# Transformer layer: two attention kinds, output projection and convolved gated feed-forward

A Trainium2 kernel in Tile, and a series of changes to it. Each change is traced through the code, then its result is given.

The kernel builds a list of steps, each with a load, an optional sum of weights, a split into two `F32R` parts, matmuls and an optional follow-up. The main loop issues the load six steps ahead, the sum four ahead and the split two ahead of the matmuls. Generators in `following`, `after` and the head queue are advanced between these and carry the evictions, norms and attention heads. Raw weights live in five `w_raw` slots, their parts in three `w_hi` and three `w_lo` slots, and most projections accumulate in single-buffered PSUM banks. Tile derives the waits from code order; a slot is handed on once every access to its earlier tile is done.

## The inputs

The reference program's inputs, by name, type and shape:

~~~text
x: float32 [1, 256, 2048]
attn_norm: float32 [1, 2048]
w_in: float32 [1, 2048, 6152]
b_forget: float32 [1, 8]
q_norm: float32 [1, 128]
k_norm: float32 [1, 128]
out_norm_fox: float32 [1, 1024]
out_norm_sb: float32 [1, 1024]
w_out: float32 [1, 2048, 2048]
ffn_norm: float32 [1, 2048]
w_up: float32 [1, 2048, 11264]
conv_w: float32 [1, 3, 11264]
conv_b: float32 [1, 11264]
w_down: float32 [1, 5632, 2048]
~~~

## The kernel

This version passes the check below. Parts that the changes do not touch are left out, as marked.

~~~python
from collections import deque
from contextlib import ExitStack
import concourse.bass as bass
import concourse.tile as tile
from concourse import mybir
from concourse._compat import with_exitstack
F32 = mybir.dt.float32
F32R = mybir.dt.float32r
AF = mybir.ActivationFunctionType
ALU = mybir.AluOpType
AX = mybir.AxisListType
P = 128
D = 2048
S = 256
NT = S // P
KT = D // P
HD = 128
NH = 8
WF = NH * HD
IN_COLS = 6 * WF + NH
DFF = 5632
NFT = DFF // P
EPS = 1e-6
BIG = -1.0e30
QSCALE = HD ** -0.5
C_ID, C_TRI, C_ONE = (P * i for i in range(3))
C_ROW = 3 * P
R_A, R_B, R_C, R_01, R_2, R_3, R_H = 0, 1, 2, 3, 4, 5, 6
C_MF = C_ROW + R_H + NH
C_MS, C_NTRI, C_NONE = (C_MF + P * i for i in range(1, 4))
C_COLS = C_MF + 4 * P
LOAD, SUM, SPLIT = 6, 4, 2
STAGGER = 3
FFN_PARTS = [(max(f, 0), f + 8) for f in range(-4, NFT - 4, 8)]
# ... lines 35 to 54 left out
):
# ... lines 56 to 66 left out
    const = ctx.enter_context(tc.tile_pool(name="const", bufs=1))
    small = ctx.enter_context(tc.tile_pool(name="small", bufs=2))
    big = ctx.enter_context(tc.tile_pool(name="big", bufs=1))
    wraw = ctx.enter_context(tc.tile_pool(name="wraw", bufs=5))
    whi = ctx.enter_context(tc.tile_pool(name="whi", bufs=3))
    wlo = ctx.enter_context(tc.tile_pool(name="wlo", bufs=3))
    psb = ctx.enter_context(tc.tile_pool(name="psb", bufs=4, space=bass.MemoryType.PSUM))
    psu_ctx = ExitStack()
    psu = psu_ctx.enter_context(tc.tile_pool(name="psu", bufs=1, space=bass.MemoryType.PSUM))
    psa = None
    def f32(t):
        return t.bitcast(F32)
    NC2 = 2 * NFT
    cs = const.tile([P, C_MF], F32, name="cs")
    prow = const.tile([50, P], F32, name="prow")
    bf = const.tile([P, NH], F32, name="bf")
    pcol = const.tile([P, 50], F32, name="pcol")
    ga = const.tile([P, KT], F32, name="ga")
    gq = const.tile([P, 1], F32, name="gq")
    junk = const.tile([P, 512], F32, name="junk")
    ccol = const.tile([P, 4, NC2], F32, name="ccol")
    R2 = const.tile([P, S], F32, name="R2")
    rstd1 = const.tile([P, NT], F32, name="rstd1")
    nrstd1 = const.tile([P, NT], F32, name="nrstd1")
    hT = big.tile([P, KT, 2, S], F32R, name="hT")
    xp = xf.rearrange("(t p) d -> p t d", p=P)
    def region(name):
        c = ExitStack()
        return c, c.enter_context(tc.tile_pool(name=name, bufs=1, side="right"))
    x_ctx, x_pool = region("xa")
    x2 = x_pool.tile([P, NT, D], F32, name="xa")
    def load_x(k, n, queue=nc.sync):
        queue.dma_start(x2[:, :, k * P : (k + n) * P], xp[:, :, k * P : (k + n) * P])
# ... lines 100 to 106 left out
    def row(i):
        return cs[:, C_ROW + i : C_ROW + i + 1]
    actx = ExitStack()
    late = actx.enter_context(tc.tile_pool(name="late", bufs=1))
    at = actx.enter_context(tc.tile_pool(name="at", bufs=1))
    tmp = actx.enter_context(tc.tile_pool(name="tmp", bufs=2))
    def rows_tile(name, which, dtype=F32):
        return late.tile([P, 512], dtype, name=name, tag=f"rows{which}", bufs=4)
# ... lines 115 to 125 left out
    def rsqrt(out_, ss, scale, n, gap=2):
        a = small.tile([P, n], F32, name="rs_a", tag=f"rs_a{n}")
        y = small.tile([P, n], F32, name="rs_y", tag=f"rs_y{n}")
        u = small.tile([P, n], F32, name="rs_u", tag=f"rs_u{n}")
        dve.tensor_scalar(a, ss, scale, EPS, op0=ALU.mult, op1=ALU.add)
        for _ in range(gap):
            yield
        act.activation(y, a, AF.Ln)
        act.activation(y, y, AF.Exp, scale=-0.5)
        dve.tensor_tensor(u, a, y, op=ALU.mult)
        dve.tensor_tensor(u, u, y, op=ALU.mult)
        dve.tensor_scalar(u, u, -0.5, 1.5, op0=ALU.mult, op1=ALU.add)
        dve.tensor_tensor(out_, y, u, op=ALU.mult)
    def columns(dst, rows, n):
        pp = psb.tile([P, 512], F32, name="pp", tag="t")
        nc.tensor.transpose(pp[:, :n], rows, ident[:n, :n])
        dve.tensor_copy(dst, pp[:, :n])
    def transposed(k):
        ps = psb.tile([P, 2, S], F32, name="ps_x", tag="t")
# ... lines 145 to 158 left out
    def squares(ss, c):
        for t in range(NT):
            act.activation(
                junk, x2[:, t, c * 512 : (c + 1) * 512], AF.Square, accum_out=ss[:, t, c : c + 1]
            )
    def token_factors(rstd, ss):
        ssum = small.tile([P, NT], F32, name="ssum", tag="ssum")
        dve.tensor_reduce(ssum, ss, axis=AX.X, op=ALU.add)
        yield from rsqrt(rstd, ssum, 1.0 / D, NT)
    steps, following, after, waiting, running, others = [], [], [], deque(), [], []
    ready = set()
    hooks = {}
    ticks = [0, -STAGGER]
    turn = [1]
    def new_step(load, sums, prepare, matmuls, follow=None):
        steps.append((load, sums, prepare, matmuls, follow))
    def advance(tasks):
        tasks[:] = [g for g in tasks if next(g, g) is not g]
    def tick():
        ticks[0] += 1
        if waiting and ticks[0] - ticks[1] >= STAGGER:
            running.append(waiting.popleft())
            ticks[1] = ticks[0]
        advance(running)
        advance(others)
    def acc_tile(name):
        nonlocal psa
        if psa is None:
            psu_ctx.close()
            psa = ctx.enter_context(
                tc.tile_pool(name="psa", bufs=1, space=bass.MemoryType.PSUM, reuse_waits="tile")
            )
        turn[0] ^= 1
        return psa.tile([P, 2, 512], F32, name=name, tag=f"acc{turn[0]}")
    def bank_tile(name, slot):
        return psu.tile([P, 512], F32, name=name, tag=f"bank{slot}")
    def load(src):
        raw = wraw.tile([P, 2048], F32, name="w_raw", tag="w_raw")
        a, b = src.shape[1:]
        nc.sync.dma_start(raw[:, : a * b].rearrange("p (a b) -> p a b", a=a), src)
        return raw
    def split(raw, a, b):
        hi = whi.tile([P, 2048], F32R, name="w_hi", tag="w_hi")
        lo = wlo.tile([P, 2048], F32R, name="w_lo", tag="w_lo")
        n = a * b
        act.copy(hi[:, :n], raw[:, :n])
        dve.tensor_tensor(lo[:, :n], raw[:, :n], f32(hi[:, :n]), op=ALU.subtract)
        return (
            hi[:, :n].rearrange("p (a b) -> p a b", a=a),
            lo[:, :n].rearrange("p (a b) -> p a b", a=a),
        )
    def rows_of(w, k0, n, c0, cols):
        return w[k0 * P : (k0 + n) * P, c0 : c0 + cols].rearrange("(k p) c -> p k c", p=P)
    def in_three(accs, parts, n, lhs, starts, stops, cut=None, middle=None):
        hi, lo = parts
        order = [(i, l, hi) for i in range(n) for l in range(2)] + [(i, 0, lo) for i in range(n)]
        for j, (i, l, r) in enumerate(order):
            if middle and 2 * j == len(order):
                middle()
            for t, o in enumerate(accs):
                nc.tensor.matmul(
                    o, lhs(i, l, t), r[:, i, :] if cut is None else r[:, i, cut], start=starts and j == 0,
                    stop=stops and j == 3 * n - 1, skip_group_check=len(accs) == 1 and not starts,
                )
    def middle():
        tick()
    def of_half(h, part, t):
        return h[:, part, t * P : (t + 1) * P]
    def of_tokens(k0):
        return lambda i, part, t: of_half(hT[:, k0 + i], part, t)
    def pieces(w, k0, n, c0, cols, matmuls, follow=None):
        mem = {}
        def loads():
            mem["raw"] = load(rows_of(w, k0, n, c0, cols))
        def prepare():
            mem["parts"] = split(mem["raw"], n, cols)
        new_step(loads, None, prepare, lambda: matmuls(mem["parts"]), follow)
    V0 = 2 * WF
    B0 = 3 * WF + NH
    VC = 344
    oFox = late.tile([P, NH, S], F32, name="oFox")
    oSb = []
    ssq = [late.tile([P, S], F32, name=f"ssq{i}") for i in range(2)]
    identR = at.tile([P, P], F32R, name="identR")
    masksR = at.tile([P, 4 * P], F32R, name="masksR")
    maskS, ntri = masksR[:, P : 2 * P], masksR[:, 2 * P :]
    mask2 = f32(masksR[:, :P]).unsqueeze(1).to_broadcast([P, 2, P])
    lf = at.tile([P, 4, NT, NH], F32, name="lf")[:, 0]
    chi = at.tile([P, S], F32R, name="chi")
    cL = at.tile([P, S], F32R, name="cL")
    cR = at.tile([P, S], F32, name="cR")
    ss1 = const.tile([P, NT, 4], F32, name="ss1")
    ss2 = const.tile([P, NT, 4], F32, name="ss2")
    def heads_tile(name):
        return at.tile([P, 4, S], F32, name=name, tag="qk", bufs=2)
    def open_outputs():
        if not oSb:
            o = at.tile([P, 4, 2, S], F32R, name="oSb", tag="v")
            oSb.extend(o[:, i] for i in range(4))
    started = {"fox": 0, "sb": 0}
    tile_of = {}
    def opening():
# ... lines 261 to 263 left out
        def piece(i):
# ... lines 265 to 285 left out
            def matmuls():
                if i == 0:
                    banks.extend([bank_tile(f"acc_v{t}", 2 * j + t) for t in range(NT)] for j in range(2))
                for j in range(2):
                    in_three(
                        [banks[j][t][:, :VC] for t in range(NT)], mem["parts", i], 2, of_tokens(2 * i),
                        i == 0, i == 7, cut=slice(j * VC, (j + 1) * VC),
                    )
                if i + 2 < 8:
                    tokens_of[i + 2]()
            tokens_of.append(tokens)
            def follow():
                v = tile_of["v"] = at.tile([P, NT, WF], F32, name="vA", tag="v")
# ... lines 299 to 310 left out
    def last_values():
        cell = []
        n_v = WF - 2 * VC
        def piece(kq):
            def matmuls(parts):
                if kq == 0:
                    cell.extend(psb.tile([P, 512], F32, name="acc_v", tag="t") for _ in range(NT))
                in_three([o[:, :VC] for o in cell], parts, 4, of_tokens(4 * kq), kq == 0, kq == 3)
# ... lines 319 to 332 left out
    def gates():
        yield
        la = tmp.tile([P, NT, NH], F32, name="la", tag="la", bufs=1)
# ... lines 336 to 339 left out
        lrep = tmp.tile([P, NT, 16, NH], F32, name="lrep", tag="t1")
# ... lines 341 to 344 left out
        pc = psb.tile([P, 512], F32, name="pc", tag="t")
# ... lines 346 to 351 left out
        clo = tmp.tile([P, S], F32, name="clo", tag="t1")
        dve.tensor_tensor(clo, pc[:, :S], f32(chi), op=ALU.subtract)
        ct = tmp.tile([P, S], F32, name="ct", tag="t1")
# ... lines 355 to 361 left out
    def token_sums():
        raw = wraw.tile([P, 2048], F32, name="h_sum", tag="w_raw")
        h = raw.rearrange("p (k s) -> p k s", k=8)
        dve.tensor_tensor(h, f32(hT[:, :8, 0, :]), f32(hT[:, :8, 1, :]), op=ALU.add)
        yield
        a11, a21, a12, a22 = h[:, :4, :P], h[:, :4, P:], h[:, 4:, :P], h[:, 4:, P:]
        dve.tensor_tensor(a11, a11, a21, op=ALU.subtract)
        dve.tensor_tensor(a21, a21, a22, op=ALU.subtract)
        yield
        dve.scalar_tensor_tensor(a22, a11, -1.0, a22, op0=ALU.mult, op1=ALU.subtract)
        dve.tensor_tensor(a12, a12, a22, op=ALU.add)
        while "x" not in ready:
            yield
        x_ctx.close()
        ctx_s, pool = region("sums")
        s = pool.tile([P, 4096 + 24], F32R, name="sums")[:, :4096].rearrange(
            "p (l n i s) -> p l n i s", l=2, n=2, i=4
        )
        sums_cell.extend((ctx_s, s))
        s2 = s.rearrange("p l n i s -> p l (n i s)")
        act.copy(s2[:, 0], raw)
        yield
        dve.tensor_tensor(s2[:, 1], raw, f32(s2[:, 0]), op=ALU.subtract)
    def of_sums(q):
        n, t = q
        return lambda i, p, _: sums_cell[1][:, p, n, i, t * P : (t + 1) * P]
    def of_raw(kb, t):
        return lambda i, p, _: of_half(hT[:, 4 * kb + i], p, t)
    def unit(c_first, c_second, dst, done):
# ... lines 391 to 394 left out
        turn[0] ^= 1
        def r(t, negative=False):
            return (nrstd1 if negative else rstd1)[:, t : t + 1]
        def product(name, new, lhs, weights, load_=(), sums=None, plus=None, follow=None):
            parts = []
            def loads():
                for key, src in load_:
                    mem[key] = load(src)
                if plus is not None:
                    nc.gpsimd.dma_start(
                        mem[weights].rearrange("p (a b) -> p a b", a=4), plus, accum_op=ALU.add
                    )
            def prepare():
                parts.extend(split(mem[weights], 4, 512))
            def matmuls():
                if new:
                    bank[name] = bank_tile(f"bank_{name}", slots[name])
                in_three([bank[name]], parts, 4, lhs, new, True)
            new_step(loads, sums, prepare, matmuls, follow)
        def plain(n, kq, order, follow=None):
            def matmuls(parts):
                for m, (t, name) in enumerate(order):
                    if m:
                        middle()
                    if name not in bank:
                        bank[name] = bank_tile(f"bank_{name}", slots[name])
                    in_three(
                        [bank[name]], parts, 4, lambda i, p, _: of_half(hT[:, 8 + 4 * kq + i], p, t),
                        name == "e" and kq == 0, True,
                    )
            pieces(wi, 8 + 4 * kq, 4, cols[n], 512, matmuls, follow)
        def sum_of(other):
            return lambda: dve.tensor_tensor(mem["11"], mem["11"], mem[other], op=ALU.add) and None
        out = {}
        def evict(name, n, t, negative=False):
            def follow():
                if not out:
                    out.update(dst())
                act.activation(out[n, t], bank[name], AF.Identity, scale=r(t, negative))
                yield
            return follow
        def add(name, n, t, negative=False):
            dve.scalar_tensor_tensor(
                out[n, t], bank[name], r(t, negative), out[n, t], op0=ALU.mult, op1=ALU.add
            )
        def then_add(*what):
            def follow():
                yield
                for w in what:
                    add(*w)
            return follow
        def finish():
            act.activation(out[0, 1], bank["a"], AF.Identity, scale=r(1))
            yield
            add("c", 0, 0)
            others.append(done(out))
# ... lines 451 to 461 left out
    def plain_unit(c_first, c_second, dst, done):
        cols, out, bank = (c_first, c_second), {}, {}
        slots = (0, 1, 2, 3) if turn[0] else (2, 3, 0, 1)
        def piece(n, kq):
            def matmuls(parts):
                if kq == 0:
                    for t in range(NT):
                        bank[n, t] = bank_tile(f"bank_p{t}", slots[2 * n + t])
                in_three(
                    [bank[n, t] for t in range(NT)], parts, 4, of_tokens(4 * kq), kq == 0, kq == 3,
                    middle=middle,
                )
            def follow():
                if not out:
                    out.update(dst())
                for t in range(NT):
                    act.activation(out[n, t], bank[n, t], AF.Identity, scale=rstd1[:, t : t + 1])
                    yield
                if n == 1:
                    others.append(done(out))
            pieces(wi, 4 * kq, 4, cols[n], 512, matmuls, follow if kq == 3 else None)
        for n in range(2):
            for kq in range(4):
                piece(n, kq)
    def row_tiles(name, which):
        def make():
            return {(n, t): rows_tile(f"{name}{n}{t}", which) for n in range(2) for t in range(NT)}
        return make
    def to_heads(rows, keys, scales):
        for n in (1, 0):
            dst = tile_of[keys[n]] = heads_tile(keys[n])
            pss = []
            for t in range(NT):
                ps = psb.tile([P, 4, P], F32, name="ps_h", tag="t")
                for h in range(4):
                    nc.tensor.transpose(ps[:, h, :], rows[n, t][:, h * HD : (h + 1) * HD], ident)
                pss.append(ps)
            yield
            for t in range(NT):
                act.activation(dst[:, :, t * P : (t + 1) * P], pss[t], AF.Identity, scale=scales[n])
    def fox_rows(half):
        def done(rows):
            order = [(1, 0), (1, 1), (0, 1), (0, 0)]
            ss = small.tile([P, 4, 4], F32, name="ss", tag="ss")
            rn = small.tile([P, 4, 4], F32, name="rn", tag="rn")
            for m, nt in enumerate(order):
                for h in range(4):
                    act.activation(
                        junk[:, :HD], rows[nt][:, h * HD : (h + 1) * HD], AF.Square,
                        accum_out=ss[:, m, h : h + 1],
                    )
                if m < 3:
                    yield
            flat = "p a b -> p (a b)"
            yield from rsqrt(rn.rearrange(flat), ss.rearrange(flat), 1.0 / HD, 16)
            for m, nt in enumerate(order):
                r3 = rows[nt].rearrange("p (h d) -> p h d", h=4)
                dve.tensor_tensor(r3, r3, rn[:, m, :].unsqueeze(2).to_broadcast([P, 4, HD]), op=ALU.mult)
                if m % 2:
                    yield
            while started["fox"] < 4 * half:
                yield
            yield from to_heads(rows, (f"qA{half}", f"kA{half}"), (gq, g_k))
            for h in range(4 * half, 4 * half + 4):
                waiting.append(fox_head(h, half))
        return done
    def sb_rows(half):
        def done(rows):
            while started["fox"] < NH or started["sb"] < 4 * half:
                yield
            if half:
                yield
                yield
            yield from to_heads(rows, (f"qB{half}", f"kB{half}"), (QSCALE, 1.0))
            ready.add(f"qB{half}")
            if "vB" in ready:
                start_sb(half)
        return done
    def start_sb(half):
        for h in range(4 * half, 4 * half + 4):
            waiting.append(sb_head(h, half))
    def value_rows():
        tile_of["vB"] = row_tiles("vB", 1)()
        return tile_of["vB"]
    def values_done(rows):
        ready.add("vB")
        for half in range(2):
            if f"qB{half}" in ready:
                start_sb(half)
        yield
    def squared(po, group, h):
        if h == 0:
            act.activation(ssq[group], po, AF.Square)
        else:
            sq = tmp.tile([P, S], F32, name="osq", tag="t1")
            act.activation(sq, po, AF.Square)
            return sq
    def fox_head(h, half):
        q, k = tile_of[f"qA{half}"][:, h % 4, :], tile_of[f"kA{half}"][:, h % 4, :]
        v = tile_of["v"]
        cRh = tmp.tile([P, 2, 3 * P], F32R, name="cRh", tag="sps")[:, 0, :S]
# ... lines 563 to 565 left out
        ps = psb.tile([P, 512], F32, name="ps_s", tag="t")[:, : 3 * P].rearrange("p (a b) -> p a b", a=3)
# ... lines 567 to 574 left out
        nm = small.tile([P, NT], F32, name="nm", tag="nm", bufs=4)
# ... lines 576 to 579 left out
        l = small.tile([P, NT], F32, name="l", tag="l", bufs=4)
        pr = tmp.tile([P, 3, P], F32, name="pr", tag="pr")
# ... lines 582 to 584 left out
        rl = small.tile([P, NT], F32, name="rl", tag="rl", bufs=4)
# ... lines 586 to 590 left out
        pt = psb.tile([P, 512], F32, name="ps_p", tag="t")[:, : 3 * P].rearrange("p (a b) -> p a b", a=3)
# ... lines 592 to 594 left out
        pT = tmp.tile([P, 3, P], F32, name="pT", tag="pT")
        act.copy(pT, pt)
        yield
        po = psb.tile([P, S], F32, name="ps_o", tag="t")
# ... lines 599 to 606 left out
    def sb_head(h, half):
        q, k = tile_of[f"qB{half}"][:, h % 4, :], tile_of[f"kB{half}"][:, h % 4, :]
        v = [tile_of["vB"][half, t] for t in range(NT)]
        ps = psb.tile([P, 512], F32, name="ps_z", tag="t")[:, : 3 * P].rearrange("p (a b) -> p a b", a=3)
# ... lines 611 to 619 left out
        e = tmp.tile([P, 3 * P], F32, name="e", tag="pr")
# ... lines 621 to 626 left out
        sps = tmp.tile([P, 2, 3 * P], F32R, name="sps", tag="sps")
# ... lines 628 to 637 left out
        w = tmp.tile([P, 3, P], F32, name="w", tag="pT")
        act.activation(w, ps, AF.Exp)
        yield
        po = psb.tile([P, S], F32, name="ps_o", tag="t")
# ... lines 642 to 646 left out
        if h >= 4:
            oSb.append(rows_tile(f"oSb{h}", 0, F32R).rearrange("p (a s) -> p a s", a=2))
        o = oSb[h]
        act.activation(o[:, 0, :], po, AF.Identity, scale=g_sb[:, h : h + 1])
# ... lines 651 to 653 left out
        )
        if sq is not None:
            dve.tensor_tensor(ssq[1], ssq[1], sq, op=ALU.add)
    plain_unit(0, WF, row_tiles("rA", 0), fox_rows(0))
    unit(512, WF + 512, row_tiles("rB", 1), fox_rows(1))
    unit(B0, B0 + WF, row_tiles("rC", 0), sb_rows(0))
    unit(B0 + 2 * WF, B0 + 2 * WF + 512, value_rows, values_done)
    D_UNIT = len(steps)
    unit(B0 + 512, B0 + WF + 512, row_tiles("rD", 0), sb_rows(1))
    W_OUT = len(steps)
    fox_cells = [
        hT[:, NH + 4 * p : NH + 4 * p + 4].rearrange("p k a s -> p (k a) s") for p in range(2)
    ]
    def fox_sums():
        h = oFox
        a11, a21, a12, a22 = h[:, :4, :P], h[:, :4, P:], h[:, 4:, :P], h[:, 4:, P:]
        dve.tensor_tensor(a11, a11, a21, op=ALU.subtract)
        dve.tensor_tensor(a21, a21, a22, op=ALU.subtract)
        yield
        dve.scalar_tensor_tensor(a22, a11, -1.0, a22, op0=ALU.mult, op1=ALU.subtract)
        dve.tensor_tensor(a12, a12, a22, op=ALU.add)
        yield
        hi, lo = fox_cells
        act.copy(hi, h)
        yield
        dve.tensor_tensor(lo, h, f32(hi), op=ALU.subtract)
    def fox_sum(q):
        n, t = q
        ts = slice(t * P, (t + 1) * P)
        return lambda i, p, _: fox_cells[p][:, 4 * n + i, ts]
    def out_unit(c0):
        w11, w12, w21, w22 = (rows_of(wo, 4 * h, 4, c0 + n * 512, 512) for h in range(2) for n in range(2))
        mem, bank = {}, {}
        def product(name, new, lhs, weights, to, load_=(), sums=None, plus=None, negative=False, first=False):
            parts = []
            n, t = to
            def loads():
                for key, src in load_:
                    mem[key] = load(src)
                if plus is not None:
                    nc.gpsimd.dma_start(
                        mem[weights].rearrange("p (a b) -> p a b", a=4), plus, accum_op=ALU.add
                    )
            def prepare():
                parts.extend(split(mem[weights], 4, 512))
            def matmuls():
                if new:
                    bank[name] = bank_tile(f"bank_{name}", 2 + "ab".index(name[0]))
                in_three([bank[name]], parts, 4, lhs, new, True)
                if first:
                    following.append(norm_of_heads(0, rgs[0]))
                    next(following[-1])
            def follow():
                while "rg0" not in ready:
                    yield
                xs = x2[:, t, c0 + n * 512 : c0 + (n + 1) * 512]
                r = (nrg0 if negative else rgs[0])[:, t : t + 1]
                dve.scalar_tensor_tensor(xs, bank[name], r, xs, op0=ALU.mult, op1=ALU.add)
            new_step(loads, sums, prepare, matmuls, follow)
        def sum_of(other):
            return lambda: dve.tensor_tensor(mem["11"], mem["11"], mem[other], op=ALU.add) and None
        yield product("a", True, of_raw(0, 0), "11", (0, 0), [("11", w11)], first=True)
        yield product("bc", True, of_raw(1, 0), "21", (0, 0), [("21", w21)])
        yield product("b", True, fox_sum(T5), "11", (1, 1), [("12", w12)], sum_of("12"))
        yield product("a", False, fox_sum(S2), "11", (1, 0), [("22", w22)], sum_of("22"), negative=True)
        yield product("b", False, fox_sum(S4), "22", (1, 0))
        yield product("a", False, fox_sum(T7), "12", (1, 1), plus=w22, negative=True)
        yield product("a", False, of_raw(1, 1), "11", (0, 1), plus=w21)
    def split_fox(h):
        act.copy(hT[:, h : h + 4, 0, :], oFox[:, h : h + 4, :])
        yield
        dve.tensor_tensor(
            hT[:, h : h + 4, 1, :], oFox[:, h : h + 4, :], f32(hT[:, h : h + 4, 0, :]), op=ALU.subtract
        )
    def norm_of_heads(group, rg):
        pg = psb.tile([P, NT], F32, name="pg", tag="t")
        for t in range(NT):
            nc.tensor.matmul(
                pg[:, t : t + 1], ssq[group][:, t * P : (t + 1) * P], ones[:, 0:1],
                start=t == 0, stop=t == NT - 1,
            )
        yield
        yield from rsqrt(rg, pg, 1.0 / WF, NT, 2 - group)
        if group == 0:
            dve.tensor_scalar(nrg0, rg, -1.0, None, op0=ALU.mult)
        ready.add(f"rg{group}")
    rgs = [const.tile([P, NT], F32, name=f"rg{i}") for i in range(2)]
    nrg0 = const.tile([P, NT], F32, name="nrg0")
    rstd2 = const.tile([P, NT], F32, name="rstd2")
    def next_rows(c):
        pairs = [(k, transposed(k)) for k in (4 * c, 4 * c + 2)]
        following.append(rows_split(pairs))
        yield
    def rows_split(pairs):
        for k, ps in pairs:
            split_tokens(ps, k, g_ffn)
            if k < KT - 4:
                yield
    cells = {}
    def out_rows(group, c, kh):
        def matmuls(parts):
            if kh == 0 and group == 0:
                cells[c] = [bank_tile(f"acc_o{t}", t) for t in range(NT)]
            elif kh == 0:
                acc = acc_tile("acc_o")
                cells[c] = [acc[:, t, :] for t in range(NT)]
            if group == 1 and kh == 1:
                while waiting or running:
                    tick()
            heads = [hT[:, 4 * kh + i] for i in range(4)] if group == 0 else oSb[4 * kh : 4 * kh + 4]
            in_three(
                cells[c], parts, 4,
                lambda i, p, t: of_half(heads[i], p, t), kh == 0, kh == 1, middle=middle,
            )
            if kh == 1 == group and c == 0:
                following.append(norm_of_heads(group, rgs[group]))
                next(following[-1])
        def follow():
            acc = cells[c]
            while f"rg{group}" not in ready:
                yield
            for t in range(NT):
                xs = x2[:, t, c * 512 : (c + 1) * 512]
                dve.scalar_tensor_tensor(
                    xs, acc[t], rgs[group][:, t : t + 1], xs, op0=ALU.mult, op1=ALU.add
                )
            if group == 1:
                after.append(next_rows(c))
                yield
                squares(ss2, c)
                if c == 3:
                    for _ in token_factors(rstd2, ss2):
                        pass
                    for t in range(NT):
                        dg2.append(small.tile([P, P], F32, name="dg", tag="dg"))
                        dve.tensor_scalar(dg2[t], ident, rstd2[:, t : t + 1], None, op0=ALU.mult)
        pieces(wo, group * NH + 4 * kh, 4, 512 * c, 512, matmuls, follow if kh else None)
    dg2 = []
    ORDER = [None, (2, 0), None, (2, 1), None, (3, 0), None, None, None, (3, 1), None]
    unit0 = out_unit(0)
    for what in ORDER:
        if what is None:
            next(unit0)
        else:
            out_rows(0, *what)
    for c, kh in ((0, 0), (1, 0), (0, 1), (1, 1), (2, 0), (2, 1), (3, 0), (3, 1)):
        out_rows(1, c, kh)
    FFN = len(steps)
    ff = fu = crow = None
    up, tokens = [], []
    def open_feed_forward():
        nonlocal ff, fu, crow
        actx.close()
        ff = ctx.enter_context(tc.tile_pool(name="ff", bufs=2))
        fu = ctx.enter_context(tc.tile_pool(name="fu", bufs=1))
        crow = ff.tile([NC2, 4, P], F32, name="crow", tag="val", bufs=1)
        nc.sync.dma_start(crow[:, :3, :], conv_w[0].rearrange("w (n p) -> n w p", p=P))
        nc.sync.dma_start(crow[:, 3, :], conv_b[0].rearrange("(n p) -> n p", p=P))
        up.extend(fu.tile([P, 2, 2 + S], F32, name=f"up{i}") for i in range(2))
        for u in up:
            dve.memset(u[:, :, 0:2], 0.0)
    def parameters():
        pr = psb.tile([P, S], F32, name="pr", tag="t")
        for t in range(NT):
            nc.tensor.matmul(pr[:, t * P : (t + 1) * P], ones, dg2[t], start=t == 0, stop=t == NT - 1)
        dve.tensor_copy(R2, pr)
        tokens.append(R2)
        pc = psb.tile([P, 4, NC2], F32, name="pcc", tag="t")
        for i in range(4):
            nc.tensor.transpose(pc[:, i, :], crow[:, i, :], ident[:NC2, :NC2])
        dve.tensor_copy(ccol, pc)
    class Part:
        def __init__(self, f_lo, f_hi):
            self.f_lo, self.f_hi = f_lo, f_hi
            self.pairs, self.gates, self.sums = [], [], []
    def convolved(ps, f0, tag, bufs):
        u = up[f0 // 2 % 2 ^ (f0 >= NFT)]
        yield
        t2 = ff.tile([P, 2, S], F32, name="t2", tag="t2")
        act.copy(t2, ps[:, :, S:])
        dve.tensor_tensor(t2, ps[:, :, :S], t2, op=ALU.add)
        R = tokens[0].unsqueeze(1).to_broadcast([P, 2, S])
# ... lines 836 to 838 left out
        a = ff.tile([P, 2, S], F32, name=tag, tag=tag, bufs=bufs)
        taps = [ff.tile([P, 2, S], F32, name="tap", tag="t2") for _ in range(2)]
        for j in range(2):
            f = f0 + j
            act.activation(
                a[:, j, :], u[:, j, 2:], AF.Identity,
                scale=ccol[:, 2, f : f + 1], bias=ccol[:, 3, f : f + 1],
            )
        for w in range(2):
            for j in range(2):
                f = f0 + j
                act.activation(
                    taps[w][:, j, :], u[:, j, w : w + S], AF.Copy, scale=ccol[:, w, f : f + 1]
# ... lines 852 to 855 left out
        return a
    def gate_follows(part, ps, f0):
        a = yield from convolved(ps, f0, "gate", 4)
        yield
        act.activation(a, a, AF.Silu)
        part.gates.append(a)
    def val_follows(part, ps, f0):
        a = yield from convolved(ps, NFT + f0, "val", 1)
        gate = part.gates[(f0 - part.f_lo) // 2]
        dve.tensor_tensor(gate, gate, a, op=ALU.mult)
        yield
        g2 = ff.tile([P, 2, 2, S], F32R, name="g2", tag="g2", bufs=7)
        act.copy(g2[:, 0], gate)
        yield
        dve.tensor_tensor(g2[:, 1], gate, f32(g2[:, 0]), op=ALU.subtract)
        part.pairs.append(g2)
        if f0 == part.f_hi - 2 and len(part.pairs) == 4:
            both = [(part.gates[n], part.gates[n + 2]) for n in range(2)]
            for g1, g2 in both:
                a11, a21 = g1[:, :, :P], g1[:, :, P:]
# ... lines 876 to 881 left out
            for gs in both:
                s = ff.tile([P, 2, 2, 2, S], F32R, name="s", tag="s")
                for i, g in enumerate(gs):
                    act.copy(s[:, 0, i], g)
                part.sums.append(s)
            yield
            for s, gs in zip(part.sums, both):
                for i, g in enumerate(gs):
                    dve.tensor_tensor(s[:, 1, i], g, f32(s[:, 0, i]), op=ALU.subtract)
    def up_pieces(part, f0, follows):
        c0 = f0 * P + (DFF if follows is val_follows else 0)
        cell = []
        def piece(kh):
            mem = {}
            def loads():
                mem["raw"] = load(rows_of(wu, 8 * kh, 8, c0, 2 * P))
            def prepare():
                mem["parts"] = split(mem["raw"], 8, 2 * P)
            def matmuls():
                if kh == 0:
                    cell.append(acc_tile("pu"))
                acc, (hi, lo) = cell[0], mem["parts"]
                halves = (range(4), range(4, 8)) if kh and part.f_lo == f0 == 0 and follows is gate_follows else (range(8),)
                for ks, low, j in [(ks, low, j) for ks in halves for low in range(2) for j in range(2)]:
                        for i in ks:
                            k = 8 * kh + i
                            nc.tensor.matmul(
                                acc[:, j, S:] if low else acc[:, j, :],
                                (lo if low else hi)[:, i, j * P : (j + 1) * P],
                                hT[:, k, 0, :] if low else hT[:, k].rearrange("p a b -> p (a b)"),
                                start=k == 0 and not low, stop=k == KT - 1 and low == 1,
                            )
            new_step(loads, None, prepare, matmuls, (lambda: follows(part, cell[0], f0)) if kh else None)
        piece(0)
        yield
        piece(1)
        yield
    def added(c, ps, t, op=ALU.add, final=False):
        xs = x2[:, t, c : c + 512]
        dve.tensor_tensor(xs, xs, ps, op=op)
        if final:
            nc.sync.dma_start(of[t * P : (t + 1) * P, c : c + 512], xs)
        yield
    def down_in_seven(part, c0):
        w11, w12, w21, w22 = (
            rows_of(wd, part.f_lo + 4 * h, 4, c0 + i * 512, 512) for h in range(2) for i in range(2)
        )
        mem = {}
        def of_pairs(h, t):
            return lambda i, p, _: part.pairs[2 * h + i // 2][:, p, i % 2, t * P : (t + 1) * P]
        def of_part_sums(q):
            n, t = q
            return lambda i, p, _: part.sums[i // 2][:, p, n, i % 2, t * P : (t + 1) * P]
        def product(bank, new, lhs, weights, to, op=ALU.add, load_=None, sums=None, plus=None):
            t, h = to
            def loads():
                for name, src in load_ or ():
                    mem[name] = load(src)
                if plus is not None:
                    nc.gpsimd.dma_start(
                        mem[weights].rearrange("p (a b) -> p a b", a=4), plus, accum_op=ALU.add
                    )
            def prepare():
                mem["parts", bank, to] = split(mem[weights], 4, 512)
            def matmuls():
                if new:
                                        mem[bank] = psb.tile([P, 512], F32, name=bank, tag="t")
                in_three([mem[bank]], mem["parts", bank, to], 4, lhs(), new, True)
            new_step(
                loads, sums, prepare, matmuls, lambda: added(c0 + 512 * h, mem[bank], t, op)
            )
        def sum_of(a, b, into):
            def sums():
                dve.tensor_tensor(mem[into], mem[a], mem[b], op=ALU.add)
            return sums
        product("bank_a", True, lambda: of_pairs(0, 0), "11", (0, 0), load_=[("11", w11)])
        yield
        product("bank_c", True, lambda: of_pairs(1, 0), "21", (0, 0), load_=[("21", w21)])
        yield
        product("bank_b", True, lambda: of_part_sums(T5), "11", (1, 1), load_=[("12", w12)], sums=sum_of("11", "12", "11"))
        yield
        product("bank_a", False, lambda: of_part_sums(S2), "11", (0, 1), ALU.subtract, [("22", w22)], sum_of("11", "22", "11"))
        yield
        product("bank_a", False, lambda: of_part_sums(T7), "12", (1, 1), ALU.subtract, plus=w22)
        yield
        product("bank_b", False, lambda: of_part_sums(S4), "22", (0, 1))
        yield
        product("bank_a", False, lambda: of_pairs(1, 1), "11", (1, 0), plus=w21)
        yield
    def down_plain(part, c, final=False):
        n = (part.f_hi - part.f_lo) // 4
        cell = []
        def piece(kh):
            mem = {}
            def loads():
                mem["raw"] = load(rows_of(wd, part.f_lo + 4 * kh, 4, c, 512))
            def prepare():
                mem["parts"] = split(mem["raw"], 4, 512)
            def matmuls():
                if kh == 0 and final:
                    acc = acc_tile("acc")
                    cell.extend(acc[:, t, :] for t in range(NT))
                elif kh == 0:
                    cell.extend(psb.tile([P, 512], F32, name="bank_a", tag="t") for _ in range(NT))
                in_three(
                    cell, mem["parts"], 4,
                    lambda i, p, t: of_half(part.pairs[2 * kh + i // 2][:, :, i % 2], p, t),
                    kh == 0, kh == n - 1,
                )
            def follow():
                for t in range(NT):
                    yield from added(c, cell[t], t, final=final)
            new_step(loads, None, prepare, matmuls, follow if kh == n - 1 else None)
        for kh in range(n):
            piece(kh)
            yield
    last = None
    for f_lo, f_hi in FFN_PARTS:
        part = Part(f_lo, f_hi)
        pieces = [
            p for f in range(f_lo, f_hi, 2) for follows in (gate_follows, val_follows)
            for p in [up_pieces(part, f, follows)] * 2
        ]
        if last is None:
            behind, at_piece = [], []
        elif last.f_hi - last.f_lo < 8:
            behind = [down_plain(last, c) for c in range(0, D, 512)]
            at_piece = range(3, 16, 4)
        else:
            behind = [g for c in (0, 1024) for g in [down_in_seven(last, c)] * 7]
            at_piece = range(16 - len(behind), 16)
        behind = deque(behind)
        for i, piece in enumerate(pieces):
            next(piece)
            if i in at_piece:
                next(behind.popleft())
        last = part
    for c in (0, 1024):
        halves = [down_plain(last, c + i * 512, final=True) for i in range(2)]
        for g in halves + halves:
            next(g)
    def factors1():
        yield from token_factors(rstd1, ss1)
        dve.tensor_scalar(nrstd1, rstd1, -1.0, None, op0=ALU.mult)
    def head_parameters():
        columns(pcol, prow, 50)
        dve.tensor_copy(identR, ident)
        dve.tensor_copy(masksR, masks)
        dve.tensor_scalar(gq, g_q, QSCALE, None, op0=ALU.mult)
    def reload_x():
        nonlocal x2
        sums_cell[0].close()
        x2 = ctx.enter_context(tc.tile_pool(name="xb", bufs=1, side="right")).tile([P, NT, D], F32, name="xb")
        for c in range(4):
            load_x(4 * c, 4, nc.gpsimd)
    def begin(task):
        next(task)
        after.append(task)
    hooks[5] = lambda: following.append(factors1())
    hooks[7] = head_parameters
    hooks[13] = lambda: begin(token_sums())
    hooks[D_UNIT + 7] = reload_x
    hooks[D_UNIT + 8] = lambda: following.append(split_fox(0))
    hooks[D_UNIT + 9] = lambda: following.append(split_fox(4))
    hooks[W_OUT - 1] = lambda: begin(fox_sums())
    hooks[FFN + 1] = parameters
    for n in range(-LOAD, len(steps) + 8):
        def at_step(ahead, what):
            if 0 <= n + ahead < len(steps) and steps[n + ahead][what]:
                return steps[n + ahead][what]()
        if n == FFN:
            open_feed_forward()
        advance(following)
        at_step(SPLIT, 2)
        advance(following)
        at_step(LOAD, 0)
        at_step(SUM, 1)
        at_step(0, 3)
        advance(after)
        tick()
        if n in hooks:
            hooks[n]()
        if 0 <= n < len(steps) and steps[n][4]:
            following.append(steps[n][4]())
def _constants():
    import numpy as np
# ... lines 1068 to 1087 left out
_INS = [
# ... lines 1089 to 1091 left out
_OUTS = [((1, S, D), "float32")]
def kernel(**inputs):
    import numpy as _np
    import concourse.bacc as _bacc
    import concourse.tile as _tile
    from concourse import mybir as _mybir
    from concourse.bass_utils import run_bass_kernel_spmd as _run
    nc = _bacc.Bacc("TRN2", target_bir_lowering=False, num_devices=1)
    given = {name: _np.ascontiguousarray(inputs[name]) for name in _INS}
    given["cst"] = _constants()
    arrays, args = {}, []
    for name, a in given.items():
        arrays[f"in_{name}_dram"] = a
        args.append(nc.dram_tensor(f"in_{name}_dram", a.shape, _mybir.dt.from_np(a.dtype), kind="ExternalInput").ap())
    for i, (shape, dtype) in enumerate(_OUTS):
        dt = _mybir.dt.from_np(_np.dtype(dtype))
        args.append(nc.dram_tensor(f"out_{i}_dram", shape, dt, kind="ExternalOutput").ap())
# ... lines 1109 to 1114 left out
~~~

## The check

Each version is built for the chip and then run in the instruction-level simulator with its race detector on. The run must end, and the outputs must be finite and agree with the reference within bounds. A version can fail by a data race (a PSUM bank conflict among them), a semaphore race, a deadlock, NaN or inf, wrong values, a read of memory that it has not written, or a refusal by the build. The simulator fills memory that was never written with NaN and refuses most reads of bytes that still belong to an earlier tile. Tile gives a tile its slot at its first write; tiles of one tag take their slots in the order in which the code first writes them, while other ready work may be reordered; a deadlock over slots is found when the kernel is built.

## Change 1, to the kernel above

~~~diff
--- before.py
+++ after.py
@@ -529,9 +529,6 @@
         def done(rows):
             while started["fox"] < NH or started["sb"] < 4 * half:
                 yield
-            if half:
-                yield
-                yield
             yield from to_heads(rows, (f"qB{half}", f"kB{half}"), (QSCALE, 1.0))
             ready.add(f"qB{half}")
             if "vB" in ready:
@@ -698,7 +695,7 @@
                 parts.extend(split(mem[weights], 4, 512))
             def matmuls():
                 if new:
-                    bank[name] = bank_tile(f"bank_{name}", 2 + "ab".index(name[0]))
+                    bank[name] = bank_tile(f"bank_{name}", "ab".index(name[0]))
                 in_three([bank[name]], parts, 4, lhs, new, True)
                 if first:
                     following.append(norm_of_heads(0, rgs[0]))
@@ -716,8 +713,8 @@
         yield product("bc", True, of_raw(1, 0), "21", (0, 0), [("21", w21)])
         yield product("b", True, fox_sum(T5), "11", (1, 1), [("12", w12)], sum_of("12"))
         yield product("a", False, fox_sum(S2), "11", (1, 0), [("22", w22)], sum_of("22"), negative=True)
+        yield product("a", False, fox_sum(T7), "12", (1, 1), plus=w22, negative=True)
         yield product("b", False, fox_sum(S4), "22", (1, 0))
-        yield product("a", False, fox_sum(T7), "12", (1, 1), plus=w22, negative=True)
         yield product("a", False, of_raw(1, 1), "11", (0, 1), plus=w21)
     def split_fox(h):
         act.copy(hT[:, h : h + 4, 0, :], oFox[:, h : h + 4, :])
@@ -733,7 +730,7 @@
                 start=t == 0, stop=t == NT - 1,
             )
         yield
-        yield from rsqrt(rg, pg, 1.0 / WF, NT, 2 - group)
+        yield from rsqrt(rg, pg, 1.0 / WF, NT, 1)
         if group == 0:
             dve.tensor_scalar(nrg0, rg, -1.0, None, op0=ALU.mult)
         ready.add(f"rg{group}")
@@ -789,7 +786,7 @@
                         dve.tensor_scalar(dg2[t], ident, rstd2[:, t : t + 1], None, op0=ALU.mult)
         pieces(wo, group * NH + 4 * kh, 4, 512 * c, 512, matmuls, follow if kh else None)
     dg2 = []
-    ORDER = [None, (2, 0), None, (2, 1), None, (3, 0), None, None, None, (3, 1), None]
+    ORDER = [None, (2, 0), None, (2, 1), None, None, (3, 0), None, None, None, (3, 1)]
     unit0 = out_unit(0)
     for what in ORDER:
         if what is None:
@@ -901,9 +898,9 @@
                 if kh == 0:
                     cell.append(acc_tile("pu"))
                 acc, (hi, lo) = cell[0], mem["parts"]
-                halves = (range(4), range(4, 8)) if kh and part.f_lo == f0 == 0 and follows is gate_follows else (range(8),)
-                for ks, low, j in [(ks, low, j) for ks in halves for low in range(2) for j in range(2)]:
-                        for i in ks:
+                for low in range(2):
+                    for j in range(2):
+                        for i in range(8):
                             k = 8 * kh + i
                             nc.tensor.matmul(
                                 acc[:, j, S:] if low else acc[:, j, :],
@@ -1011,6 +1008,8 @@
             behind = [g for c in (0, 1024) for g in [down_in_seven(last, c)] * 7]
             at_piece = range(16 - len(behind), 16)
         behind = deque(behind)
+        if last is None:
+            pieces[1], pieces[2] = pieces[2], pieces[1]
         for i, piece in enumerate(pieces):
             next(piece)
             if i in at_piece:
@@ -1043,7 +1042,7 @@
     hooks[D_UNIT + 7] = reload_x
     hooks[D_UNIT + 8] = lambda: following.append(split_fox(0))
     hooks[D_UNIT + 9] = lambda: following.append(split_fox(4))
-    hooks[W_OUT - 1] = lambda: begin(fox_sums())
+    hooks[W_OUT] = lambda: after.append(fox_sums())
     hooks[FFN + 1] = parameters
     for n in range(-LOAD, len(steps) + 8):
         def at_step(ahead, what):
@@ -1051,10 +1050,10 @@
                 return steps[n + ahead][what]()
         if n == FFN:
             open_feed_forward()
+        at_step(LOAD, 0)
         advance(following)
         at_step(SPLIT, 2)
         advance(following)
-        at_step(LOAD, 0)
         at_step(SUM, 1)
         at_step(0, 3)
         advance(after)
~~~

The change moves the `out_unit` products to banks 0 and 1, reorders them and `ORDER`, starts `fox_sums` later, issues loads before splits, shortens waits and interleaves the first up pieces. Two things are to be checked: whether banks 0 and 1 are never claimed by `acc_o` tiles while `out_unit` still accumulates there, and whether `mem["11"]` holds each product's own weights when `split` reads it.

`bank_tile` uses the tag `bank{slot}`, and `psu` has `bufs=1`. Counted from `W_OUT`, the steps are now `a` 0, `(2, 0)` 1, `bc` 2, `(2, 1)` 3, `b` 4, `a` 5, `(3, 0)` 6, `a` 7, `b` 8, `a` 9, `(3, 1)` 10. `bank_a` takes bank 0 at step 0 and is still accumulated into at step 9. `out_rows` keeps `bank_tile(f"acc_o{t}", t)`, so `acc_o0` wants bank 0 at step 1 and its matmuls wait.

Step 1's `acc_o1` takes bank 1 ahead of step 2's `bank_bc`, and step 3's `follow` reads it behind `acc_o0`. So steps 1 to 3 keep their `w_hi` tiles, all of `bufs=3`. The kernel's `manual_schedule` keeps PE's matmuls in the order written, so steps 5, 7 and 9 stand behind step 1's waiting matmuls, `bank_a` never gets them, and bank 0 never frees. The circle is closed. `w_raw` fills with `"11"`, `"12"`, `"22"` and the tiles of steps 6 and 10, so step 11's load stalls.

`mem["11"]` fails too: step 5's sum adds `"22"` in iteration 1, before iteration 2 splits it for `b`. That spoils values only in a run; the slots jam in the build.

Verdict: it deadlocks.

Result: the version deadlocked.

~~~text
DeadlockException: Deadlock detected!
Tile acc_o0_2526 (needed by I-2528, InstMatmult from kernel.py::219) is waiting for a slot of tag 'bank0' of pool 'psu' (bufs=1); all of that tag's slots are held by bank_a_2470.
Tile w_raw_2669 (needed by I-2670, InstDMACopy from kernel.py::198) is waiting for a slot of tag 'w_raw' (without tag= or offset=, a tile's tag is its name) of pool 'wraw' (bufs=5); all of that tag's slots are held by w_raw_2229, w_raw_2390, w_raw_2421, w_raw_2461, w_raw_2639.
If the tiles on a line above must be live at the same time, raise bufs= for their tag or give some of them another tag.
  line 1108, in kernel: with _tile.TileContext(nc) as tc:
~~~

## Change 2, to the kernel above

This one passes the check and is taken as given; later changes start from it.

~~~diff
--- before.py
+++ after.py
@@ -529,9 +529,6 @@
         def done(rows):
             while started["fox"] < NH or started["sb"] < 4 * half:
                 yield
-            if half:
-                yield
-                yield
             yield from to_heads(rows, (f"qB{half}", f"kB{half}"), (QSCALE, 1.0))
             ready.add(f"qB{half}")
             if "vB" in ready:
@@ -733,7 +730,7 @@
                 start=t == 0, stop=t == NT - 1,
             )
         yield
-        yield from rsqrt(rg, pg, 1.0 / WF, NT, 2 - group)
+        yield from rsqrt(rg, pg, 1.0 / WF, NT, 1)
         if group == 0:
             dve.tensor_scalar(nrg0, rg, -1.0, None, op0=ALU.mult)
         ready.add(f"rg{group}")
@@ -789,7 +786,7 @@
                         dve.tensor_scalar(dg2[t], ident, rstd2[:, t : t + 1], None, op0=ALU.mult)
         pieces(wo, group * NH + 4 * kh, 4, 512 * c, 512, matmuls, follow if kh else None)
     dg2 = []
-    ORDER = [None, (2, 0), None, (2, 1), None, (3, 0), None, None, None, (3, 1), None]
+    ORDER = [None, (2, 0), None, None, (2, 1), None, None, None, (3, 0), (3, 1), None]
     unit0 = out_unit(0)
     for what in ORDER:
         if what is None:
@@ -1051,10 +1048,10 @@
                 return steps[n + ahead][what]()
         if n == FFN:
             open_feed_forward()
+        at_step(LOAD, 0)
         advance(following)
         at_step(SPLIT, 2)
         advance(following)
-        at_step(LOAD, 0)
         at_step(SUM, 1)
         at_step(0, 3)
         advance(after)
~~~

## Change 3, on top of change 2

~~~diff
--- before.py
+++ after.py
@@ -750,7 +750,7 @@
     def out_rows(group, c, kh):
         def matmuls(parts):
             if kh == 0 and group == 0:
-                cells[c] = [bank_tile(f"acc_o{t}", t) for t in range(NT)]
+                cells[c] = [bank_tile(f"acc_o{t}", 2 + t) for t in range(NT)]
             elif kh == 0:
                 acc = acc_tile("acc_o")
                 cells[c] = [acc[:, t, :] for t in range(NT)]
~~~

The change gives the group 0 `acc_o` tiles of `out_rows` bank slots 2 and 3 in place of 0 and 1. Two things are to be checked: whether no `acc_o` tile needs the slot of a bank that `out_unit` has yet to accumulate into or read, and whether every `psu` tile has been read when `acc_tile` closes `psu_ctx`.

`psu` has `bufs=1` for each bank tag. Counted from `W_OUT`, the steps are `a` 0, `(2, 0)` 1, `bc` 2, `b` 3, `(2, 1)` 4, `a` 5, `b` 6, `a` 7, `(3, 0)` 8, `(3, 1)` 9, `a` 10. `bank_a` takes bank 2 at step 0 and receives products until step 10. Step 1 now first writes `acc_o0` in bank 2 and `acc_o1` in bank 3, ahead of `bank_bc` in bank 3.

`acc_o0` waits for `bank_a`, so step 1 keeps its `w_hi` tile. `bc` and `b` stand behind `acc_o1`, which is read only after step 4, so they keep theirs. That is all of `bufs=3`, but the kernel's `manual_schedule` already keeps PE's matmuls in the order written: steps 5, 7 and 10 stand behind step 1's waiting matmuls, and `bank_a` never receives them. Bank 2 stays held and the circle is closed. `w_raw` fills with `"11"`, `"12"`, `"22"` and the tiles of steps 4 and 8, so step 9's load stalls.

The first `acc_tile` call is in step 11, after step 10's `follow` has been issued; that order is right, but the build jams earlier.

Verdict: it deadlocks.

Result: the version deadlocked.

~~~text
DeadlockException: Deadlock detected!
Tile acc_o0_2528 (needed by I-2530, InstMatmult from kernel.py::219) is waiting for a slot of tag 'bank2' of pool 'psu' (bufs=1); all of that tag's slots are held by bank_a_2470.
Tile w_raw_2605 (needed by I-2606, InstDMACopy from kernel.py::198) is waiting for a slot of tag 'w_raw' (without tag= or offset=, a tile's tag is its name) of pool 'wraw' (bufs=5); all of that tag's slots are held by w_raw_2229, w_raw_2341, w_raw_2390, w_raw_2421, w_raw_2575.
If the tiles on a line above must be live at the same time, raise bufs= for their tag or give some of them another tag.
  line 1106, in kernel: with _tile.TileContext(nc) as tc:
~~~

## Change 4, on top of change 2

~~~diff
--- before.py
+++ after.py
@@ -898,9 +898,9 @@
                 if kh == 0:
                     cell.append(acc_tile("pu"))
                 acc, (hi, lo) = cell[0], mem["parts"]
-                halves = (range(4), range(4, 8)) if kh and part.f_lo == f0 == 0 and follows is gate_follows else (range(8),)
-                for ks, low, j in [(ks, low, j) for ks in halves for low in range(2) for j in range(2)]:
-                        for i in ks:
+                for low in range(2):
+                    for j in range(2):
+                        for i in range(8):
                             k = 8 * kh + i
                             nc.tensor.matmul(
                                 acc[:, j, S:] if low else acc[:, j, :],
~~~

The change removes the split into two halves of the first gate's second up piece, so every piece runs all eight blocks per `low` and `j`. Two things are to be checked: whether `hT` blocks 12 to 15 are written before that piece's matmuls read them, and whether `start` still falls only on the first matmul into each bank of `acc`.

Counted from `FFN`, `out_rows(1, 3, 1)` is step -1. In iteration 0 its `follow` runs in the first `advance(following)`: it updates the last 512 columns of `x2` and appends `next_rows(3)`. `advance(after)` of the same iteration transposes k = 12 and 14, two blocks each, and appends `rows_split`. In iteration 1 the first `advance(following)` starts it. `if k < KT - 4: yield` is false for both, so both `split_tokens` calls are issued there. `at_step(0, 3)` follows and issues the piece with `kh` 1, blocks 8 to 15. The writes stand before the reads, and Tile makes the matmuls wait; the two halves let all products of blocks 8 to 11 go before those of blocks 12 to 15.

`acc` is `[P, 2, 512]` in fp32, so each `j` is one 2 KiB bank. `start=k == 0 and not low` holds once per `j`, in the piece with `kh` 0, and with `low` outermost that matmul is the first into its bank. The edited piece has k of 8 or more and never starts. It issues the same products, and `stop` still falls on each bank's last. Only the order of additions changes.

Verdict: it passes the check.

Result: the version passed the check.
